# A change to a kernel

A Trainium2 kernel in raw Bass. Each change is traced through the code before it is run; then its result is given, and at the end why.

## The inputs

From the reference program:

~~~python
D_MODEL = 1024
BATCH = 1
SEQ = 512
DEPTH = 2
DEC_BATCH = 1
DEC_SEQ = 256
PAST_LEN = 128
GRID_W = 64
NORM_EPS = 1e-6
GLA_HEADS = 4
GLA_DK = 64
GLA_DV = 128
GLA_RANK = 16
GLA_GATE_NORM = 16.0
GLA_CHUNK = 64
FNET_GROUPS = 4
FNET_GW = 128
ATTN_HEADS = 8
KV_HEADS = 2
HEAD_DIM = 128
ROPE_THETA = 10000.0
Q_BLOCK = 128
FFN_HIDDEN = -(-8 * D_MODEL // (3 * 256)) * 256
AB_IN = 2 * GLA_HEADS * GLA_DK + 2 * GLA_HEADS * GLA_DV + 2 * GLA_RANK + FNET_GROUPS * FNET_GW
AB_OUT = GLA_HEADS * GLA_DV + FNET_GROUPS * FNET_GW
C_IN = (ATTN_HEADS + 2 * KV_HEADS) * HEAD_DIM
kernel_name = 'hybrid_gla_fnet_axial_gqa_encoder'
_drawn_inputs = setup_inputs
def setup_inputs(seed: int = 0) -> dict:
    key = jax.random.key(seed)
    ks = jax.random.split(key, 24)
    ne = (DEPTH + 1) // 2
    no = DEPTH // 2
    f32 = jnp.float32
    def nrm(k, shape, scale):
        return jax.random.normal(k, shape, f32) * scale
    def gain(k, shape):
        return 1.0 + 0.01 * jax.random.normal(k, shape, f32)
    return {
        'x_prompt': nrm(ks[0], (BATCH, SEQ, D_MODEL), 1.0),
        'x_sample': nrm(ks[1], (DEC_BATCH, DEC_SEQ, D_MODEL), 1.0),
        'ab_norm': gain(ks[2], (ne, D_MODEL)),
        'ab_w_in': nrm(ks[3], (ne, D_MODEL, AB_IN), D_MODEL ** -0.5),
        'gla_up_f': nrm(ks[4], (ne, GLA_RANK, GLA_HEADS * GLA_DK), GLA_RANK ** -0.5),
        'gla_bias_f': nrm(ks[5], (ne, GLA_HEADS * GLA_DK), 0.1),
        'gla_up_b': nrm(ks[6], (ne, GLA_RANK, GLA_HEADS * GLA_DK), GLA_RANK ** -0.5),
        'gla_bias_b': nrm(ks[7], (ne, GLA_HEADS * GLA_DK), 0.1),
        'gla_out_norm': gain(ks[8], (ne, GLA_DV)),
        'ab_w_out': nrm(ks[9], (ne, AB_OUT, D_MODEL), AB_OUT ** -0.5),
        'c_norm': gain(ks[10], (no, D_MODEL)),
        'c_w_in': nrm(ks[11], (no, D_MODEL, C_IN), D_MODEL ** -0.5),
        'c_q_norm': gain(ks[12], (no, HEAD_DIM)),
        'c_k_norm': gain(ks[13], (no, HEAD_DIM)),
        'c_w_out': nrm(ks[14], (no, ATTN_HEADS * HEAD_DIM, D_MODEL), (ATTN_HEADS * HEAD_DIM) ** -0.5),
        'ffn_norm': gain(ks[15], (DEPTH, D_MODEL)),
        'ffn_w_gate': nrm(ks[16], (DEPTH, D_MODEL, FFN_HIDDEN), D_MODEL ** -0.5),
        'ffn_w_up': nrm(ks[17], (DEPTH, D_MODEL, FFN_HIDDEN), D_MODEL ** -0.5),
        'ffn_w_down': nrm(ks[18], (DEPTH, FFN_HIDDEN, D_MODEL), FFN_HIDDEN ** -0.5),
    }
def setup_inputs(seed=0):
    import zlib
    import numpy as np
    out = dict(_drawn_inputs(seed))
    spreads = {}
    factors = {'ab_norm': 5.455,
     'gla_bias_f': 4.393,
     'gla_bias_b': 4.549,
     'gla_out_norm': 8.0,
     'c_norm': 8.0,
     'c_q_norm': 23.482,
     'c_k_norm': 8.0,
     'ffn_norm': 5.987}
    for name, (base, spread) in spreads.items():
        noise = np.random.default_rng([zlib.crc32(name.encode()), seed]).standard_normal(out[name].shape)
        drawn = base * np.exp(spread * noise) if base else spread * noise
        out[name] = __import__('jax').numpy.asarray(drawn.astype(out[name].dtype))
    for name, factor in factors.items():
        out[name] = (out[name] * factor).astype(out[name].dtype)
    return out
~~~

## The kernel

This version passes the check below. Parts that the changes do not touch are left out, as marked.

~~~python
from contextlib import ExitStack
import itertools
import numpy as np
import concourse.bass as bass
import concourse.mybir as mybir
from concourse.alu_op_type import AluOpType as ALU
ACT = mybir.ActivationFunctionType
F32 = mybir.dt.float32
F32R = mybir.dt.float32r
AX = mybir.AxisListType
P = 128
D = 1024
KT = D // P
SEQ, DEC = 512, 256
TOK = SEQ + DEC
TT = TOK // P
HALF = TOK // 2
HT = TT // 2
EPS = 1e-6
HEADS, DK, DV, RANK, CHUNK = 4, 64, 128, 16, 64
NCH = TOK // CHUNK
GATE_NORM = 16.0
FG, FW = 4, 128
AH, KVH, HD = 8, 2, 128
FFN = 2816
FT = FFN // P
CHUNKS = (4, 6, 6, 6)
assert sum(CHUNKS) == FT
# ... lines 29 to 37 left out
EARLY_KT = (AH - 3, AH - 2, AH - 2)
EARLY_UNITS = len(EARLY_KT)
C_UNITS = ([("k", j, (AH + j) * HD) for j in range(KVH)] + [("v", j, (AH + KVH + j) * HD) for j in range(KVH)]
           + [("q", j, j * HD) for j in range(AH)] + [("o", j, j * P) for j in range(EARLY_UNITS)])
QK = [(n, kind, j) for n, (kind, j, _) in enumerate(C_UNITS) if kind in "qk"]
QUARTERS = 4
LOAD_BANKS = 3
PRODUCTS = 7
SEGMENTS = [("load", KT), ("ab", len(AB_UNITS)), ("fnet", 4), ("ab_out", KT)]
for _l in range(2):
    if _l:
        SEGMENTS += [("c", len(C_UNITS)), ("c_out", KT)]
    for _c, _t in enumerate(CHUNKS):
        SEGMENTS += [(f"gate_up{_l}{_c}", PRODUCTS * _t), (f"down{_l}{_c}", KT)]
BASE, _n = {}, 0
for _name, _k in SEGMENTS:
# ... lines 54 to 59 stand in the diff
COUNTED = []
_half, _holds, _turns, _free, _order, _pairs = 0, [None] * 4, [0] * 4, [None] * 4, [0, 1], 0
def _load(slots):
    slot = min((s for s in _order if s in slots), key=_order.index)
# ... lines 64 to 68 left out
def _item(n, halves):
# ... lines 70 to 72 left out
    before = [_holds[(_half + j) % 4] for j in range(halves)]
    FREED_BY[n] = max((b for b in before if b is not None), default=None)
    PREP.setdefault(FREED_BY[n], []).append(n)
# ... lines 76 to 78 left out
for _name, _k in SEGMENTS:
    if _name.startswith("gate_up"):
        for _i in range(_k // PRODUCTS):
            _first = _pairs % FT == 0
            if _first:
                _order[:] = [s for s in _order if s < 2] + [2, 3]
            _both = [_load((0, 1, 2, 3)) for _ in range(2)]
            for _j in range(PRODUCTS):
                _m = BASE[_name] + PRODUCTS * _i + _j
                _item(_m, 1)
                RAW_AT[_m], PAIR_OF[_m] = _both, (_pairs, _j)
            for _slot, _ in _both:
                _free[_slot] = _m
            _pairs += 1
    elif _name != "load":
        for _j in range(_k):
            _m = BASE[_name] + _j
            _item(_m, 2)
            RAW_AT[_m] = [_load((0, 1, 2, 3) if _name.startswith("down") else (0, 1))]
            _free[RAW_AT[_m][0][0]] = _m
    COUNTED += [not _name.startswith("gate_up") and _name != "fnet"] * _k
CHAIN = {"ab": 0, "o": 1, "ffn0": 1 + HEADS, "c": 2 + HEADS, "qk": 3 + HEADS, "ffn1": 3 + HEADS + len(QK)}
# ... lines 101 to 103 left out
HK = KT // 2
H_LO = [[(c, k)] for k in range(HK) for c in (0, 6)]
for _k in range(HK - 2):
    H_LO += [[(1, _k)], [(3, _k), (4, _k)], [(5, _k)], [(2, _k)]]
H_LO += [[(1, HK - 2)], [(3, HK - 2), (4, HK - 2)]]
H_LO += [[(5, HK - 2)], [(2, HK - 2)], [(1, HK - 1)], [(3, HK - 1)], [(4, HK - 1)], [(5, HK - 1)], [(2, HK - 1)]]
H_HI = H_LO[:2 * KT + 4] + [[(1, HK - 1)], [(3, HK - 1)], [(4, HK - 1)], [(2, HK - 1)], [(5, HK - 1)]]
H_READY = {part: n + 1 for n, parts in enumerate(H_LO) for part in parts}
H_SPLIT = {part: n + 1 for n, parts in enumerate(H_HI) for part in parts}
H_PARTS = len(H_LO)
H_FULL, N_SUMS = KT + 1, 4 * HK
# ... lines 115 to 118 left out
STATES = ([(c, c + 1, c == a) for a, b in SEQS for c in range(a, b - 1)],
          [(c, c - 1, c == b - 1) for a, b in SEQS for c in range(b - 1, a, -1)])
NS = len(STATES[0])
ORDER = [[(m, 1 + max(i for i, (_, nxt, _) in enumerate(STATES[d]) if nxt // 2 == m)) for m in tiles]
         for d, tiles in enumerate(((0, 1, 2, 3, 4, 5), (3, 2, 1, 0, 5, 4)))]
assert TT == 6 and SEQ == 4 * P
FIRSTS = ({a for a, _ in SEQS}, {b - 1 for _, b in SEQS})
STEPS, ITEMS, LAST_STEP = [], [], []
for _h in range(AH):
    for _s, _len in ((0, SEQ), (SEQ, DEC)):
        for _q in range(_len // P):
            STEPS.append((len(ITEMS), _h, _s, _len, _q))
        ITEMS.append((_h, _s, _len))
        LAST_STEP.append(len(STEPS) - 1)
HEAD_STEPS = len(STEPS) // AH
# ... lines 134 to 136 left out
UNIT_OF = [n for n, _, _ in QK]
TURN_LOADS = 4
LAG = 3
for _n, (_kind, _j, _) in enumerate(C_UNITS):
    if _kind == "v":
        _put(8 * (_n + 1) + 2, "values_turn", _j)
for _i, (_n, _kind, _j) in enumerate(QK):
    _at = 8 * (_n + 1)
    if _kind == "q":
        for _r in range(HEAD_STEPS):
            _t = _j * HEAD_STEPS + _r
            _put(_at + 11 + _r + LAG, "flip", _t)
            if _t in LAST_STEP:
                _put(_at + 13 + _r + LAG, "values", LAST_STEP.index(_t))
                _put(_at + 14 + _r + LAG, "result", LAST_STEP.index(_t))
for _i, (_n, _kind, _j) in enumerate(QK):
# ... lines 153 to 171 left out
def trunk_kernel(nc, x_prompt, x_sample, ab_w_in, ab_w_out, c_w_in, c_w_out, w_gate, w_up, w_down,
                 columns, up_pad, tables, rope, dft, y_prompt, y_sample):
    ctx = ExitStack()
    with ctx:
# ... lines 176 to 205 left out
        minus = at("minus", [2, HK], fresh(2 * HK * 4))
        middle = at("middle", [FG, 2, 2], fresh(FG * 4 * 4))
# ... lines 208 to 213 left out
        T_AT = [Treg + j * KB3 for j in (2, 3, 4, 5, 1, 0)]
# ... lines 215 to 222 left out
        f_ab = at("f_ab", [FG, TOK], Dreg)
# ... lines 224 to 235 left out
        wave = at("wave", [2, FG, TT, FW], A, F32R)
# ... lines 237 to 244 left out
        raw_more = at("w_raw_more", [2, KT, P], B + 2 * max(CHUNKS) * KB3)
        raws = [raw[:, 0, :, :], raw[:, 1, :, :], raw_more[:, 0, :, :], raw_more[:, 1, :, :]]
        hpair = at("h_pair", [PRODUCTS, HK, 2, HALF], A, F32R)
        assert A + PRODUCTS * HK * 2 * HALF * 4 <= T_AT[4] + KB3 - HK * P * 4
        wsum = [at("w_sum0", [HK, P], T_AT[4] + KB3 - HK * P * 4), at("w_sum1", [HK, P], upw_at)]
# ... lines 250 to 276 left out
        def sem(name):
            return ctx.enter_context(nc.semaphore(name))
        x_landed = [sem(f"x_landed{j}") for j in range(QUARTERS)]
        ident_landed, columns_landed, up_landed = sem("ident_landed"), sem("columns_landed"), sem("up_landed")
        rope_landed = sem("rope_landed")
        weights_landed = [sem(f"weights_landed{j}") for j in range(4)]
        hi_split, lo_split = sem("hi_split"), sem("lo_split")
# ... lines 284 to 290 stand in the diff
        y_scaled = sem("y_scaled")
        sq_ready, sq_summed, sum_zeroed = sem("sq_ready"), sem("sq_summed"), sem("sum_zeroed")
        colsum_done, root_done, inv_done = sem("colsum_done"), sem("root_done"), sem("inv_done")
        bc_done, bc_read = sem("bc_done"), sem("bc_read")
# ... lines 295 to 307 left out
        kv_done, kv_added, state_sum = sem("kv_done"), sem("kv_added"), sem("state_sum")
# ... lines 309 to 311 left out
        mixed_hi, mixed_lo = sem("mixed_hi"), sem("mixed_lo")
# ... lines 313 to 315 left out
        silu_done, prod_done, act_hi, act_lo = sem("silu_done"), sem("prod_done"), sem("act_hi"), sem("act_lo")
        qk_sq, turn_landed, turn_scaled, rope_gained = sem("qk_sq"), sem("turn_landed"), sem("turn_scaled"), sem("rope_gained")
        qk_cos, qk_sum, qk_hi, qk_lo = sem("qk_cos"), sem("qk_sum"), sem("qk_hi"), sem("qk_lo")
        s_done, s_max, s_neg, s_exp, s_inv, s_norm = (sem("s_done"), sem("s_max"), sem("s_neg"), sem("s_exp"),
                                                      sem("s_inv"), sem("s_norm"))
        pT_done, pT_read, pv_done, pv_hi, pv_lo = (sem("pT_done"), sem("pT_read"), sem("pv_done"), sem("pv_hi"),
                                                   sem("pv_lo"))
        input_passed = sem("input_passed")
        y_turned, y_first, y_second = sem("y_turned"), sem("y_first"), sem("y_second")
        y_stored = sem("y_stored")
        def flip_bank(j):
            return misc_ps[:, 2, :] if j % 2 == 0 else unit_ps[:, 1, 0, :]
# ... lines 328 to 335 stand in the diff
            if i < 2 * FG - 1:
                eng.wait_ge(wave_done, i + 1)
            else:
                eng.wait_ge(unit_done, BASE["fnet"] + 1)
# ... lines 340 to 344 left out
        def token_product(eng, part, g):
            if part and g < 2:
                eng.wait_ge(y_done, FG - 1 + 2)
            elif not part and g < FG - 1:
# ... lines 349 to 353 left out
        def _(sp):
            for part in range(QUARTERS):
                features = slice(part * D // QUARTERS, (part + 1) * D // QUARTERS)
                for tiles, source in ((slice(0, SEQ // P), x_prompt), (slice(SEQ // P, TT), x_sample)):
                    sp.dma_start(x_tok[:, tiles, features],
                                 source[:, features].rearrange("(m p) d -> p m d", p=P)).then_inc(x_landed[part], 16)
            turn = itertools.count()
            def free_slot():
                slot, end = LOADS[next(turn)]
                if end is not None:
                    sp.wait_ge(lo_split, end - KT + 1)
                return slot
            def weights(src, kt):
# ... lines 367 to 372 stand in the diff
                    sp.wait_ge(qk_sum, i)
                for quarter in range(4):
                    to, of = quarter * HD // 4, (quarter ^ 1) * HD // 4
                    sp.dma_start(T[0][to:to + HD // 4, :], T[2 + i % 2][of:of + HD // 4, :]).then_inc(turn_landed, 16)
            assert free_slot() == RAW_AT[BASE["ab"]][0][0] == 0
            for n, (_, _, c) in enumerate(AB_UNITS[1:]):
                weights(ab_w_in[:, c:c + P], KT)
            for j in range(4):
                slot = free_slot()
                sp.dma_start(raws[slot], dft[j].rearrange("p (k n) -> p k n", k=KT)).then_inc(weights_landed[slot], 16)
            for j in range(KT):
                weights(ab_w_out[:, j * P:(j + 1) * P], KT)
            for layer in range(2):
                if layer:
                    for n, (kind, _, c) in enumerate(C_UNITS):
# ... lines 388 to 393 left out
                    for n in range(KT):
                        if len(C_UNITS) + n - TURN_LOADS in UNIT_OF:
                            turn_head(UNIT_OF.index(len(C_UNITS) + n - TURN_LOADS))
                        first = EARLY_KT[n] if n < EARLY_UNITS else 0
                        weights(c_w_out[first * P:, n * P:(n + 1) * P], KT - first)
                first = 0
                for c, tiles in enumerate(CHUNKS):
                    for i in range(tiles):
                        if c == 0 and i == 1:
# ... lines 403 to 408 stand in the diff
            assert next(turn) == len(LOADS)
            def store(rows, tiles, sl):
                sp.dma_start(rows.rearrange("(m p) d -> p m d", p=P), y_tok[:, tiles, sl]).then_inc(y_stored, 16)
            for n in range(KT):
                sl = slice(n * P, (n + 1) * P)
                sp.wait_ge(y_first, n + 1)
                if n == KT - 1:
                    store(y_prompt[0:HALF, sl], slice(0, HT), sl)
                sp.wait_ge(y_second, n + 1)
# ... lines 418 to 422 left out
            sp.wait_ge(y_stored, 16 * (2 * KT + 1))
        @block.tensor
        def _(pe):
# ... lines 426 to 429 left out
            def linear(n, slot, pair, kt, waits, middle=None, ready=None, passed=None):
                pe.wait_ge(lo_split, n - KT + 1)
# ... lines 432 to 446 left out
            def linear_halves(n, slot, pair, kt, waits):
                pe.wait_ge(lo_split, n - KT + 1)
# ... lines 449 to 476 left out
            def gate_ranks(k):
                n = BASE["ab"]
                pe.wait_ge(lo_split, n - KT + 1)
# ... lines 480 to 497 left out
            def turn_keys(d, t):
# ... lines 499 to 501 left out
                elif d and t == 0:
                    pe.wait_ge(state_sum, NS)
# ... lines 504 to 546 left out
            def keys_values(d, i):
                c = STATES[d][i][0]
                rows = slice(c % 2 * CHUNK, (c % 2 + 1) * CHUNK)
                if i >= 2:
                    pe.wait_ge(state_sum, NS * d + i - 1)
# ... lines 552 to 577 left out
            def tile_output(d, r):
                m, states = ORDER[d][r]
                pe.wait_ge(att_masked, TT * d + r + 1)
                pe.wait_ge(state_sum, NS * d + states)
# ... lines 582 to 625 left out
            for i in range(2 * FG):
                g, b, part = i // 2, i % 4, i % 2
                if i == 0:
                    pe.wait_ge(lo_split, n - KT + 1)
                    pe.wait_ge(folded, FOLDS * FG)
                    pe.wait_ge(att_masked, 2 * TT)
                    pe.wait_ge(state_sum, 2 * NS)
# ... lines 633 to 642 left out
                last.then_inc(unit_done if i == 2 * FG - 1 else wave_done, 1)
            for h in (0, 1):
                broadcast_head(h)
            pe.wait_ge(wave_lo, 2 * FG)
            for j in range(2):
                n = BASE["fnet"] + 1 + j
                pe.wait_ge(lo_split, n - KT + 1)
# ... lines 650 to 660 left out
            pe.wait_ge(lo_split, n - KT + 1)
# ... lines 662 to 674 left out
            def product(n, combined, bank, starts):
                half = HALF_AT[n]
                pe.wait_ge(lo_split, n - KT + 1)
                for k in range(HK):
                    if PAIR_OF[n][0] % FT == 0:
                        pe.wait_ge(hp_lo, H_PARTS * (PAIR_OF[n][0] // FT) + H_READY[combined, k])
# ... lines 681 to 736 left out
            def ffn(layer, pair):
                done = FT * layer
                for c, tiles in enumerate(CHUNKS):
# ... lines 740 to 759 left out
                    pe.wait_ge(lo_split, n - KT + 1)
                    pe.wait_ge(gate_scaled, 2 * (done - 1))
                    pe.wait_ge(c11_sum, done)
                    pe.wait_ge(act_lo, done - 1)
                    down_tiles(0, 0, tiles - 1)
                    pe.wait_ge(lo_split, n - KT + 2)
                    pe.wait_ge(c21_sum, done)
                    pe.wait_ge(gate_scaled, 2 * done)
                    if c == 0:
                        down_tiles(1, 0, tiles - 1)
                        pe.wait_ge(act_lo, done)
                        down_tiles(0, tiles - 1, tiles)
                        down_tiles(1, tiles - 1, tiles)
                    else:
                        pe.wait_ge(act_lo, done)
                        down_tiles(0, tiles - 1, tiles)
                        down_tiles(1, 0, tiles)
                    for j in range(2, KT):
                        pe.wait_ge(lo_split, n - KT + j + 1)
# ... lines 779 to 804 left out
            def attention_scores(j):
                _, h, s0, ln, qt = STEPS[j]
                pe.wait_ge(qk_lo, KVH + h + 1)
# ... lines 808 to 814 left out
            def flip(j):
# ... lines 816 to 823 left out
                last.then_inc(pT_done, 1)
# ... lines 825 to 834 left out
            def between(slot):
                for what, i in PLAN.get(slot, ()):
                    if what == "sums":
                        head_sums(i)
                    elif what == "broadcast":
                        broadcast(CHAIN["qk"] + i)
                    elif what == "scores":
                        attention_scores(i)
                    elif what == "flip":
                        flip(i)
                    elif what == "values":
                        values(i)
                    elif what == "values_turn":
# ... lines 848 to 855 left out
            for j, (kind, _, _) in enumerate(C_UNITS):
                n = BASE["c"] + j
                pe.wait_ge(lo_split, n - KT + 1)
# ... lines 859 to 884 left out
            for j in range(KT):
                n = BASE["c_out"] + j
                first = EARLY_KT[j] if j < EARLY_UNITS else 0
                (linear if j < KT - 1 else linear_halves)(n, n % 2, pairB[:, first:, :, :], KT - first,
# ... lines 889 to 891 left out
        def _(act):
            act.dma_start(tab[:, :, :], tables.rearrange("p (a b) -> p a b", a=3)).then_inc(ident_landed, 16)
            act.dma_start(cols[:, :], columns).then_inc(columns_landed, 16)
            act.dma_start(raws[0][:, :, 0:2 * RANK], ab_w_in[:, C_L:C_L + 2 * RANK].rearrange(
                "(k p) n -> p k n", p=P)).then_inc(weights_landed[0], 16)
            act.dma_start(upw[0:2 * RANK, :, :], up_pad.rearrange("p (a b) -> p a b", a=4)).then_inc(up_landed, 16)
            def split_hi(n):
                if FREED_BY[n] is not None:
                    act.wait_ge(unit_done, FREED_BY[n] + 1)
                if n not in PAIR_OF:
                    slot, turn = RAW_AT[n][0]
                    act.wait_ge(weights_landed[slot], 16 * turn)
                    if n == BASE["fnet"]:
                        act.activation(turns[:, 0, :], raws[slot][:, 0, :], ACT.Copy).then_inc(hi_split, 1)
# ... lines 906 to 908 left out
                    act.activation(unit_hi(n)[:, 0:tiles, 0:used], raws[slot][:, 0:tiles, 0:used],
                                   ACT.Copy).then_inc(hi_split, 1)
                    return
                (q, j), source = PAIR_OF[n], product_source(n)
                if j in (0, 1, 5):
# ... lines 914 to 920 stand in the diff
                    split_hi(m)
            def finish(f, n_read, r, gain, pair, tile, odd):
                if not isinstance(f, int) or f >= 2:
                    act.wait_ge(sq_summed, f - 1)
# ... lines 925 to 937 left out
            def decays(dt):
# ... lines 939 to 946 left out
                end = slice(CHUNK - 1, TOK, CHUNK) if d == 0 else slice(0, TOK, CHUNK)
                act.activation(dec[:, dt, :], gcum[:, dt, end], ACT.Exp, scale=1.0 / GATE_NORM).then_inc(decay_ready, 1)
# ... lines 949 to 962 left out
            for j, (kind, k, _) in enumerate(AB_UNITS):
# ... lines 964 to 991 left out
            for m in range(TT):
# ... lines 993 to 997 left out
                elif m in (3, 4):
                    keys_turned(1, m - 3)
            for r, (m, _) in enumerate(ORDER[1]):
                act.wait_ge(o_read, TT + r + 1)
                if r == 0:
                    act.wait_ge(folded, FOLDS * FG)
# ... lines 1004 to 1007 left out
            for i in range(2 * FG):
# ... lines 1009 to 1027 left out
            def squared(layer, f):
                r = 2 * layer + 1
                act.wait_ge(sq_summed, KT * r + f)
                if f == 0:
                    act.wait_ge(colsum_done, CHAIN["c" if layer else "ab"] + 1)
                    if layer:
                        act.wait_ge(pv_done, len(ITEMS))
                        act.wait_ge(pT_done, len(STEPS))
# ... lines 1036 to 1038 left out
            def part_hi(combined, f, source):
                act.activation(hpair[:, combined, f % HK, 0, :], source, ACT.Copy).then_inc(hp_hi, 1)
            def project(seg, layer):
                full, sums, parts = H_FULL * layer, N_SUMS * layer, H_PARTS * layer
                first, second = slice(0, HALF), slice(HALF, TOK)
                for f in range(KT):
# ... lines 1045 to 1065 left out
                    act.wait_ge(n_ready, sums + HK + 3 * k + 2)
                    act.activation(hpair[:, 3:5, k, 0, :], nsum[:, :, :], ACT.Copy).then_inc(hp_hi, 1)
                    squared(layer, f)
                    act.wait_ge(n_ready, sums + HK + 3 * k + 3)
# ... lines 1070 to 1078 left out
                act.wait_ge(n_ready, sums + HK + 3 * k + 2)
# ... lines 1080 to 1086 left out
                act.wait_ge(n_ready, sums + HK + 3 * k + 3)
# ... lines 1088 to 1106 left out
            def ffn(layer, acts, nxt):
                done = FT * layer
                for c, tiles in enumerate(CHUNKS):
                    for i in range(tiles):
# ... lines 1111 to 1138 left out
                        if i < tiles - 1:
                            first_kept(layer, q + 1, n + PRODUCTS)
# ... lines 1141 to 1143 left out
                    out_projection(f"down{layer}{c}", *(nxt if c == len(CHUNKS) - 1 and nxt else ()))
# ... lines 1145 to 1150 left out
            def head_root(i):
# ... lines 1152 to 1154 left out
                if QK[i][1] == "q":
# ... lines 1156 to 1160 left out
            def head_hi(i):
                if QK[i][1] == "k":
# ... lines 1163 to 1165 left out
                pair = kpair[:, QK[i][2]] if QK[i][1] == "k" else pairB[:, QK[i][2]]
                act.activation(pair[:, 0, :], T[4][:, :], ACT.Copy).then_inc(qk_hi, 1)
            def exponentials(j):
                _, h, s0, ln, qt = STEPS[j]
                act.wait_ge(s_neg, j + 1)
                if j >= 3:
                    act.wait_ge(pT_done, j - 2)
# ... lines 1173 to 1175 left out
            def flipped(j):
                a, _, _, ln, qt = STEPS[j]
                act.wait_ge(pT_done, j + 1)
# ... lines 1179 to 1186 left out
            def gained_ropes(kind, turn):
                act.wait_ge(rope_landed, 16 * turn)
                for part, col in enumerate((COL[kind + "n"], COL[kind + "n_turned"])):
# ... lines 1190 to 1193 left out
            for slot in range(SLOTS):
# ... lines 1195 to 1203 left out
                for what, i in PLAN.get(slot, ()):
                    if what == "sums":
                        head_root(i)
                    elif what == "split":
                        head_hi(i)
                    elif what == "scores":
                        exponentials(i)
                    elif what == "values":
                        result_hi(i)
                    elif what == "values_turn":
# ... lines 1214 to 1220 left out
        def _(dve):
            def split_lo(n):
                dve.wait_ge(hi_split, n - KT + 1)
                if n not in PAIR_OF:
                    if n == BASE["fnet"]:
                        dve.tensor_copy(turns[:, 1, :], raws[RAW_AT[n][0][0]][:, 1, :]).then_inc(lo_split, 1)
                        return
                    tiles, used = DEPTH.get(n, KT), 2 * RANK if n == BASE["ab"] else P
                    dve.tensor_tensor(unit_lo(n)[:, 0:tiles, 0:used], raws[RAW_AT[n][0][0]][:, 0:tiles, 0:used],
                                      unit_hi(n)[:, 0:tiles, 0:used].bitcast(F32), ALU.subtract).then_inc(lo_split, 1)
# ... lines 1231 to 1257 stand in the diff
                       else cols[:, bass.ds(COL[gain] + tile, 1)])
                dve.scalar_tensor_tensor(pair[:, tile, 1, :], x[:, tile, :], col, pair[:, tile, 0, :].bitcast(F32),
                                         ALU.mult, ALU.subtract).then_inc(h_lo, 1)
# ... lines 1261 to 1282 left out
            for layer in range(2):
                dve.tensor_scalar(minus[:, layer, :], cols[:, COL[f"ffn{layer}"]:COL[f"ffn{layer}"] + HK], -1.0, None,
# ... lines 1285 to 1296 left out
            def fourier_input(g, n):
                if g < 2:
                    dve.wait_ge(vT_done, HEADS)
                elif g < FG - 1:
                    dve.wait_ge(folded, FOLDS * (g - 1))
                dve.tensor_tensor(two(f_tile[g][:, :]), ups(n), rstd[:, :, :], ALU.mult).then_inc(unit_read, 1)
            def fold(g, n):
                f = f_tile[g]
                dve.wait_ge(unit_read, reads(n))
                for s0, ln in ((0, SEQ), (SEQ, DEC)):
                    first, mirrored = f[:, s0 + 1:s0 + ln // 2], f[:, s0 + ln - 1:s0 + ln // 2:-1]
                    for odd, op in enumerate((ALU.add, ALU.subtract)):
                        to = s0 + odd * ln // 2
                        dve.tensor_tensor(f_ab[:, g, to + 1:to + ln // 2], first, mirrored, op).then_inc(folded, 1)
# ... lines 1311 to 1315 left out
            for j, (kind, k, _) in enumerate(AB_UNITS):
# ... lines 1317 to 1322 left out
                elif kind == "q":
                    dve.scalar_tensor_tensor(two(q_ab[:, k, :]), ups(n), DK ** -0.5, rstd[:, :, :], ALU.mult,
                                             ALU.mult).then_inc(unit_read, 1)
                elif kind == "v":
# ... lines 1327 to 1329 left out
                elif kind == "f":
# ... lines 1331 to 1337 left out
                if j in (2, 3):
                    d = j - 2
                    for dt in (2 * d, 2 * d + 1):
                        dve.wait_ge(z_done, dt + 1)
                        bank = 2 * (dt % 2)
                        dve.tensor_scalar(two(gcum[:, dt, :]), misc_ps[:, bank:bank + 2, 0:HALF],
                                          cols[:, COL["bias"] + dt:COL["bias"] + dt + 1], None, ALU.add).then_inc(z_read, 1)
                if j in (3, 5):
                    d = (j - 3) // 2
                    for dt in (2 * d, 2 * d + 1):
# ... lines 1348 to 1354 left out
                        dve.tensor_tensor_scan(gcum[:, dt, ::step], reset[:, d, ::step], T[5][:, ::step], 0.0, ALU.mult,
                                               ALU.add).then_inc(gate_summed, 1)
# ... lines 1357 to 1364 left out
            def next_state(d, i):
                c, nxt, first = STATES[d][i]
                dve.wait_ge(kv_done, NS * d + i + 1)
                kv = misc_ps[:, i % 2, 0:2 * P].rearrange("p (t e) -> p t e", t=2)
                decay = dec[:, 2 * d:2 * d + 2, c].unsqueeze(2).to_broadcast([P, 2, P])
                if not first:
                    dve.wait_ge(state_sum, NS * d + i)
                    dve.tensor_tensor(kv_sum[:, :, :], kv, state[:, c, :, :], ALU.add).then_inc(kv_added, 1)
                    dve.wait_ge(kv_added, sum(not f for _, _, f in (STATES[0] + STATES[1])[0:NS * d + i + 1]))
                    kv = kv_sum[:, :, :]
                dve.tensor_tensor(state[:, nxt, :, :], kv, decay, ALU.mult).then_inc(state_sum, 1)
# ... lines 1376 to 1380 left out
            def both_directions(r):
# ... lines 1382 to 1385 left out
                dve.tensor_tensor(o, unit_ps[:, 0, r % 2, :].rearrange("p (h i) -> p h i", h=HEADS), o,
                                  ALU.add).then_inc(o_read, 1)
# ... lines 1388 to 1398 left out
            dve.wait_ge(folded, FOLDS * (FG - 1))
# ... lines 1400 to 1426 left out
            def head_out(h):
# ... lines 1428 to 1432 left out
                dve.tensor_tensor(pairB[:, h, 1, :], t[:, :], pairB[:, h, 0, :].bitcast(F32),
                                  ALU.subtract).then_inc(mixed_lo, 1)
            dve.wait_ge(o_gated, TT)
            for i in range(2 * FG):
# ... lines 1437 to 1444 left out
            for part, (s0, ln) in enumerate(((0, SEQ), (SEQ, DEC))):
                if part:
                    ahead(BASE["fnet"] + 3)
                for g in range(FG):
                    dve.wait_ge(mixed_hi, HEADS + FG * part + (g | part) + 1)
                    dve.tensor_tensor(pairB[:, HEADS + g, 1, s0:s0 + ln], sample_bank(g) if part else misc_ps[:, g, :],
                                      pairB[:, HEADS + g, 0, s0:s0 + ln].bitcast(F32), ALU.subtract).then_inc(mixed_lo, 1)
            def part_lo(count, combined, f, source):
                dve.wait_ge(hp_hi, count)
                dve.tensor_tensor(hpair[:, combined, f % HK, 1, :], source, hpair[:, combined, f % HK, 0, :].bitcast(F32),
                                  ALU.subtract).then_inc(hp_lo, 1)
            def project(seg, layer):
                full, sums, parts = H_FULL * layer, N_SUMS * layer, H_PARTS * layer
                gains = COL[f"ffn{layer}"]
                first, second = slice(0, HALF), slice(HALF, TOK)
                def square_summed(f):
# ... lines 1461 to 1463 left out
                    dve.tensor_tensor(sumsq[:, :], sumsq[:, :], T[2][:, :], ALU.add).then_inc(sq_summed, 1)
                def lo(combined, f, source):
                    part_lo(parts + H_SPLIT[combined, f % HK], combined, f, source)
                def differences(f):
                    k, tile = f - HK, T[f % 2]
# ... lines 1469 to 1472 left out
                    dve.wait_ge(n_ready, sums + HK + 3 * k + 1)
                    dve.scalar_tensor_tensor(nsum[:, 0, :], x[:, k, first], minus[:, layer, k:k + 1], nsum[:, 1, :],
                                             ALU.mult, ALU.add).then_inc(n_ready, 1)
                def fourth(f):
                    k = f - HK
                    dve.wait_ge(n_ready, sums + HK + 3 * k + 2)
                    if k:
                        dve.wait_ge(hp_lo, parts + H_READY[5, k - 1])
                    dve.tensor_tensor(T[3][:, first], T[f % 2][:, first], nsum[:, 0, :], ALU.add).then_inc(n_ready, 1)
                dve.wait_ge(minus_ready, 2)
                for f in range(KT - 1):
                    n = BASE[seg] + f
                    dve.wait_ge(unit_done, n + 1)
                    dve.tensor_tensor(two(x[:, f, :]), ups(n), two(x[:, f, :]), ALU.add).then_inc(unit_read, 1)
                    ahead(n)
                    dve.wait_ge(h_full, full + f + 1)
                    if f < HK:
                        dve.tensor_tensor(T[3][:, second], T[0][:, first], T[0][:, second], ALU.subtract).then_inc(n_ready, 1)
                        lo(0, f, T[0][:, first])
# ... lines 1492 to 1496 left out
                    lo(1, f, T[f % 2][:, first])
                    dve.wait_ge(hp_hi, parts + H_SPLIT[3, f - HK])
                    dve.tensor_tensor(hpair[:, 3:5, f - HK, 1, :], nsum[:, :, :], hpair[:, 3:5, f - HK, 0, :].bitcast(F32),
                                      ALU.subtract).then_inc(hp_lo, 1)
                    fourth(f)
                    if f < KT - 2:
                        lo(5, f, T[3][:, first])
# ... lines 1504 to 1507 left out
                dve.tensor_tensor(x[:, f, first], unit_ps[:, n % 2, 0, 0:HALF], x[:, f, first], ALU.add).then_inc(x_half, 1)
                lo(5, f - 1, T[3][:, first])
                lo(2, f - 1, T[(f - 1) % 2][:, second])
                lo(1, f, T[f % 2][:, first])
                square_summed(f - 1)
                dve.wait_ge(unit_done, n + 1)
                dve.tensor_tensor(x[:, f, second], unit_ps[:, n % 2, 1, 0:HALF], x[:, f, second], ALU.add).then_inc(unit_read, 1)
                split_lo(PREP[n][0])
# ... lines 1516 to 1525 stand in the diff
                square_summed(f)
            def first_copied(f):
                dve.wait_ge(y_turned, 2 * f + 1)
                dve.tensor_copy(y_tok[:, 0:HT, f * P:(f + 1) * P],
                                misc_ps[:, 2 * (f % 2), 0:HALF].rearrange("p (m e) -> p m e", m=HT)).then_inc(y_first, 1)
            def last_tile(n):
                f, units = KT - 1, 2 * KT * len(CHUNKS)
                for h in range(2):
# ... lines 1534 to 1543 left out
                    dve.tensor_tensor(x[:, f, tokens], x[:, f, tokens], T[1][:, tokens], ALU.add).then_inc(
                        unit_read if h else x_half, 1)
                first_copied(KT - 1)
            def down(layer, c, q, r=None, gain=None, pair=None):
                stored = layer == 1 and c == len(CHUNKS) - 1
                for f in range(KT):
# ... lines 1550 to 1556 left out
                    else:
                        dve.wait_ge(act_lo, q + 1)
                    dve.tensor_tensor(two(T[1][:, :]), down_banks(layer, f), rstd[:, :, :], ALU.mult).then_inc(
                        y_scaled, 1)
                    dve.wait_ge(y_scaled, KT * (len(CHUNKS) * layer + c) + f + 1)
                    dve.tensor_tensor(x[:, f, :], x[:, f, :], T[1][:, :], ALU.add).then_inc(unit_read, 1)
# ... lines 1563 to 1572 left out
            def ffn(layer, acts, nxt):
                done = FT * layer
                def tile_lo(q, i):
                    dve.wait_ge(act_hi, q + 1)
                    dve.tensor_tensor(acts[:, i, 1, :], T[1][:, :], acts[:, i, 0, :].bitcast(F32),
                                      ALU.subtract).then_inc(act_lo, 1)
                for c, tiles in enumerate(CHUNKS):
                    for i in range(tiles):
                        q, n = done + i, BASE[f"gate_up{layer}{c}"] + PRODUCTS * i
# ... lines 1582 to 1586 left out
                        dve.wait_ge(unit_done, n + 2)
                        if q % FT == 0:
                            dve.wait_ge(hp_lo, H_PARTS * (layer + 1))
                        dve.tensor_tensor(T[0][:, 0:HALF], T[3][:, HALF:], banks[:, cb, 0:HALF], ALU.add).then_inc(c11_sum, 1)
# ... lines 1591 to 1596 stand in the diff
                        if q % FT == 0:
                            inverse(CHAIN[f"ffn{layer}"])
                        ahead(n + 4)
                        if q % FT == 0:
# ... lines 1601 to 1618 left out
                    down(layer, c, done - 1, *(nxt if c == len(CHUNKS) - 1 and nxt else ()))
            project("ab_out", 0)
            ffn(0, pairB, (2, "c", pairA))
            def evacuate_half(j, half):
                n, (kind, k, _) = BASE["c"] + j, C_UNITS[j]
# ... lines 1624 to 1627 left out
                elif kind == "o":
                    done = dve.tensor_tensor(x[:, k, half * HALF:(half + 1) * HALF], ps,
                                             x[:, k, half * HALF:(half + 1) * HALF], ALU.add)
# ... lines 1631 to 1638 left out
            def head_inverse(i):
                g = CHAIN["qk"] + i
                if QK[i][1] == "k":
# ... lines 1642 to 1644 left out
                dve.reciprocal(q_scale[:, QK[i][2], :], root[:, g % 2, :]).then_inc(inv_done, 1)
            def turned(i):
                dve.wait_ge(turn_landed, 4 * 16 * (i + 1))
                dve.wait_ge(rope_gained, 2 if QK[i][1] == "k" else 4)
# ... lines 1649 to 1651 left out
                dve.tensor_tensor(T[4][:, :], T[4][:, :], T[0][:, :], ALU.add).then_inc(qk_sum, 1)
                if QK[i][1] == "k":
# ... lines 1654 to 1656 left out
            def largest(j):
                _, h, s0, ln, qt = STEPS[j]
# ... lines 1659 to 1666 left out
            def normalized(j):
                ln = STEPS[j][3]
# ... lines 1669 to 1679 left out
            for slot in range(SLOTS):
# ... lines 1681 to 1683 left out
                elif slot % 8 == 4 and j < len(C_UNITS):
                    evacuate_half(j, 0)
                for what, i in PLAN.get(slot, ()):
                    if what == "sums":
                        head_inverse(i)
                    elif what == "turn":
                        turned(i)
                    elif what == "scores":
                        largest(i)
                    elif what == "softmax":
                        normalized(i)
                    elif what == "result":
# ... lines 1696 to 1701 left out
        def _(pool):
            def squares(r, g_last):
# ... lines 1704 to 1707 left out
                for f in range(KT):
# ... lines 1709 to 1711 left out
                    pool.tensor_tensor(sumsq[:, :], sumsq[:, :], tile[:, :], ALU.add).then_inc(sq_summed, 1)
# ... lines 1713 to 1721 left out
            for e in range(2):
                if e:
                    pool.wait_ge(qpad_zeroed, 1)
                pool.memset(qpad[e * DK:(e + 1) * DK, 1 - e:HEADS:2, :], 0.0).then_inc(qpad_zeroed, 1)
# ... lines 1726 to 1731 stand in the diff
            pool.wait_ge(h_lo, KT * 2)
            load_ropes()
            for i, (n, kind, k) in enumerate(QK):
                pair = kpair[:, k] if kind == "k" else pairB[:, k]
# ... lines 1736 to 1738 left out
                pool.wait_ge(unit_read, reads(BASE["c"] + n))
                pool.wait_ge(rope_gained, 2 if kind == "k" else 4)
                if i:
                    pool.wait_ge(qk_lo, i)
# ... lines 1743 to 1748 stand in the diff
    same = (i[:, None] // CHUNK) == (i[None, :] // CHUNK)
    forward = same & (i[:, None] <= i[None, :])
    backward = same & (i[:, None] >= i[None, :])
    return np.concatenate([ident, forward, backward], axis=1).astype(np.float32)
# ... lines 1753 to 1812 left out
~~~

## The check

Each version is built for the chip and then run in the instruction-level simulator with its race detector on. The run must end, and the outputs must be finite and agree with the reference within bounds. A version can fail by a data race, a semaphore race, a deadlock, NaN or inf, wrong values, a read of memory that it has not written, or a refusal by the build. The simulator fills memory that was never written with NaN and refuses most reads of bytes that still belong to an earlier tile.

## Change 1, to the kernel above

~~~diff
--- before.py
+++ after.py
@@ -54,6 +54,7 @@
     BASE[_name] = _n
     _n += _k
 FNET_END = BASE["ab_out"]
+PAIR_AT = [BASE[f"gate_up{_l}{_c}"] + PRODUCTS * _i for _l in range(2) for _c, _t in enumerate(CHUNKS) for _i in range(_t)]
 DEPTH = {BASE[f"down{_l}{_c}"] + _j: _t for _l in range(2) for _c, _t in enumerate(CHUNKS) for _j in range(KT)}
 HALF_AT, FREED_BY, PREP, RAW_AT, LOADS = {}, {}, {}, {}, []
 PAIR_OF = {}
@@ -284,7 +285,9 @@
         unit_done, unit_read = sem("unit_done"), sem("unit_read")
         h_hi, h_lo = sem("h_hi"), sem("h_lo")
         h_squared = sem("h_squared")
-        sums_ready = sem("sums_ready")
+        sum_landed = [sem(f"sum_landed{j}") for j in range(2)]
+        up_added, gate_added, tops_added, ups_added, all_added = (sem("up_added"), sem("gate_added"), sem("tops_added"),
+                                                                  sem("ups_added"), sem("all_added"))
         h_full, n_ready, hp_hi, hp_lo = sem("h_full"), sem("n_ready"), sem("hp_hi"), sem("hp_lo")
         p1_kept, u2_kept, p7_kept = sem("p1_kept"), sem("u2_kept"), sem("p7_kept")
         c11_sum, c21_sum, c22_sum, gate_scaled = sem("c11_sum"), sem("c21_sum"), sem("c22_sum"), sem("gate_scaled")
@@ -328,8 +331,9 @@
         values_bank = unit_ps[:, 1, 1, :]
         def product_source(n):
             (gate, _), (up, _) = RAW_AT[n]
-            return (raws[gate][:, 0:HK, :], raws[gate][:, HK:, :], wsum[1][:, :, :], raws[gate][:, 0:HK, :],
-                    wsum[0][:, :, :], raws[up][:, HK:, :], wsum[1][:, :, :])[PAIR_OF[n][1]]
+            q, j = PAIR_OF[n]
+            return (raws[gate][:, 0:HK, :], raws[gate][:, HK:, :], wsum[q % 2][:, :, :], raws[gate][:, 0:HK, :],
+                    raws[up][:, 0:HK, :], raws[up][:, HK:, :], wsum[q % 2][:, :, :])[j]
         def keys_banks(t):
             return misc_ps[:, 2 * t:2 * t + 2, :]
         def wave_product(eng, i):
@@ -367,6 +371,16 @@
                 slot = free_slot()
                 sp.dma_start(raws[slot][:, 0:kt, :], src.rearrange("(k p) n -> p k n", p=P)).then_inc(
                     weights_landed[slot], 16)
+            def first_sum(q, src):
+                if q == 0:
+                    sp.wait_ge(mixed_lo, HEADS + 2 * FG)
+                    sp.wait_ge(state_sum, 2 * NS)
+                elif q == FT:
+                    sp.wait_ge(qk_lo, len(QK))
+                    sp.wait_ge(pT_done, len(STEPS))
+                if q >= 2:
+                    sp.wait_ge(lo_split, PAIR_AT[q - 2] + PRODUCTS - KT)
+                sp.dma_start(wsum[q % 2][:, :, :], src.rearrange("(k p) n -> p k n", p=P)).then_inc(sum_landed[q % 2], 16)
             def turn_head(i):
                 sp.wait_ge(unit_read, reads(BASE["c"] + UNIT_OF[i]))
                 if i:
@@ -403,6 +417,8 @@
                             sp.wait_ge(unit_done, BASE[f"gate_up{layer}0"])
                         for mat in (w_gate, w_up):
                             weights(mat[layer][:, (first + i) * P:(first + i + 1) * P], KT)
+                        first_sum(FT * layer + first + i,
+                                  w_up[layer][0:HK * P, (first + i) * P:(first + i + 1) * P])
                     for j in range(KT):
                         weights(w_down[layer][first * P:(first + tiles) * P, j * P:(j + 1) * P], tiles)
                     first += tiles
@@ -914,7 +930,7 @@
                     slot, turn = RAW_AT[n][j == 5]
                     act.wait_ge(weights_landed[slot], 16 * turn)
                 else:
-                    act.wait_ge(sums_ready, 4 * q + {2: 2, 3: 3, 4: 1, 6: 4}[j])
+                    act.wait_ge({2: gate_added, 3: tops_added, 4: ups_added, 6: all_added}[j], 16 * (q + 1))
                 act.activation(whi[:, HALF_AT[n], :, :], source, ACT.Copy).then_inc(hi_split, 1)
             def ahead(n):
                 for m in PREP.get(n, ()):
@@ -1231,27 +1247,9 @@
                     return
                 dve.tensor_tensor(wlo[:, HALF_AT[n], :, :], product_source(n), whi[:, HALF_AT[n], :, :].bitcast(F32),
                                   ALU.subtract).then_inc(lo_split, 1)
-            def weight_sums(n):
-                q, j = PAIR_OF[n]
-                (gate, _), (up, turn) = RAW_AT[n]
-                if j == 1:
-                    dve.wait_ge(weights_landed[up], 16 * turn)
-                    dve.tensor_tensor(wsum[0][:, :, :], raws[up][:, 0:HK, :], raws[up][:, HK:, :], ALU.add).then_inc(sums_ready, 1)
-                    dve.wait_ge(sums_ready, 4 * q + 1)
-                    dve.tensor_tensor(wsum[1][:, :, :], wsum[0][:, :, :], raws[gate][:, 0:HK, :], ALU.add).then_inc(sums_ready, 1)
-                elif j == 2:
-                    dve.wait_ge(sums_ready, 4 * q + 2)
-                    dve.tensor_tensor(raws[gate][:, 0:HK, :], raws[gate][:, 0:HK, :], raws[up][:, 0:HK, :], ALU.add).then_inc(
-                        sums_ready, 1)
-                elif j == 5:
-                    dve.wait_ge(sums_ready, 4 * q + 3)
-                    dve.wait_ge(lo_split, n - KT)
-                    dve.tensor_tensor(wsum[1][:, :, :], wsum[1][:, :, :], raws[gate][:, HK:, :], ALU.add).then_inc(sums_ready, 1)
             def ahead(n):
                 for m in PREP.get(n, ()):
                     split_lo(m)
-                    if m in PAIR_OF:
-                        weight_sums(m)
             def gain_lo(f, gain, pair, tile):
                 dve.wait_ge(h_hi, f + 1)
                 col = (cols[:, COL[gain] + tile:COL[gain] + tile + 1] if isinstance(tile, int)
@@ -1516,10 +1514,8 @@
                 dve.wait_ge(h_full, full + f + 2)
                 differences(f)
                 lo(3, f, nsum[:, 0, :])
-                weight_sums(PREP[n][0])
                 lo(4, f, nsum[:, 1, :])
                 split_lo(PREP[n][1])
-                weight_sums(PREP[n][1])
                 fourth(f)
                 lo(5, f, T[3][:, first])
                 lo(2, f, T[f % 2][:, second])
@@ -1591,6 +1587,8 @@
                         ahead(n + 1)
                         ahead(n + 2)
                         ahead(n + 3)
+                        if q:
+                            dve.wait_ge(act_lo, q)
                         dve.wait_ge(p7_kept, q + 1)
                         dve.wait_ge(unit_done, n + 5)
                         dve.tensor_tensor(T[1][:, HALF:], T[3][:, 0:HALF], banks[:, xb, 0:HALF], ALU.subtract).then_inc(c22_sum, 1)
@@ -1726,6 +1724,44 @@
             pool.wait_ge(att_done, TT)
             keys(2)
             keys(3)
+            def weight_sums(layer):
+                def slots(q):
+                    return RAW_AT[PAIR_AT[q]]
+                def with_lower_up(q):
+                    up, turn = slots(q)[1]
+                    pool.wait_ge(weights_landed[up], 16 * turn)
+                    pool.wait_ge(sum_landed[q % 2], 16 * (q // 2 + 1))
+                    pool.dma_start(wsum[q % 2][:, :, :], raws[up][:, HK:, :], accum_op=ALU.add).then_inc(up_added, 16)
+                def with_upper_gate(q):
+                    gate, turn = slots(q)[0]
+                    pool.wait_ge(weights_landed[gate], 16 * turn)
+                    pool.wait_ge(up_added, 16 * (q + 1))
+                    pool.dma_start(wsum[q % 2][:, :, :], raws[gate][:, 0:HK, :], accum_op=ALU.add).then_inc(gate_added, 16)
+                def upper_parts(q):
+                    (gate, _), (up, _) = slots(q)
+                    pool.wait_ge(gate_added, 16 * (q + 1))
+                    pool.wait_ge(lo_split, PAIR_AT[q] - KT + 1)
+                    pool.dma_start(raws[gate][:, 0:HK, :], raws[up][:, 0:HK, :], accum_op=ALU.add).then_inc(tops_added, 16)
+                def up_parts(q):
+                    up, _ = slots(q)[1]
+                    pool.wait_ge(tops_added, 16 * (q + 1))
+                    pool.dma_start(raws[up][:, 0:HK, :], raws[up][:, HK:, :], accum_op=ALU.add).then_inc(ups_added, 16)
+                def all_parts(q):
+                    gate, _ = slots(q)[0]
+                    pool.wait_ge(lo_split, PAIR_AT[q] + 2 - KT + 1)
+                    pool.dma_start(wsum[q % 2][:, :, :], raws[gate][:, HK:, :], accum_op=ALU.add).then_inc(all_added, 16)
+                first, end = FT * layer, FT * (layer + 1)
+                with_lower_up(first)
+                with_upper_gate(first)
+                for q in range(first, end):
+                    upper_parts(q)
+                    if q + 1 < end:
+                        with_lower_up(q + 1)
+                    up_parts(q)
+                    all_parts(q)
+                    if q + 1 < end:
+                        with_upper_gate(q + 1)
+            weight_sums(0)
             squares(2, CHAIN["ffn0"])
             def load_ropes():
                 pool.dma_start(ropes[:, :, :], rope.rearrange("p (a t) -> p a t", a=2)).then_inc(rope_landed, 16)
@@ -1743,6 +1779,7 @@
                 pool.tensor_tensor(T[4][:, :], T[2 + i % 2][:, :], ropes[:, 0, :], ALU.mult).then_inc(qk_cos, 1)
                 pool.wait_ge(qk_hi, i + 1)
                 pool.tensor_tensor(pair[:, 1, :], T[4][:, :], pair[:, 0, :].bitcast(F32), ALU.subtract).then_inc(qk_lo, 1)
+            weight_sums(1)
 def _tables():
     ident = np.eye(P)
     i = np.arange(P)
~~~

### Trace

1. The hunks, in order.
 - `PAIR_AT`: first item index of each of the 22+22 pairs.
 - `sums_ready` is replaced by `sum_landed[0..1]`, `up_added`, `gate_added`, `tops_added`, `ups_added`, `all_added`.
 - `product_source`: j=2 and j=6 read `wsum[q % 2]`; j=4 reads `raws[up][:, 0:HK, :]`.
 - SP gains `first_sum`, a DMA of the upper up rows into `wsum[q % 2]`, called after each pair's two `weights`.
 - ACT `split_hi`: j=2,3,4,6 wait on the new semaphores.
 - DVE loses `weight_sums`, in `ahead` and in `project`.
 - DVE gains `dve.wait_ge(act_lo, q)` before the `c22_sum` write of T[1].
 - Pool gains `weight_sums(layer)`, accumulating DMAs, called before `squares(2, ...)` and at its end.

2. Are the sums the same numbers? Old: `wsum[0]` = up_top+up_bot (j=4), `wsum[1]` = that + gate_top (j=2), gate_top+up_top (j=3), and `wsum[1]` + gate_bot (j=6). New: wsum is up_top from DRAM, then += up_bot, then += gate_top (j=2). `upper_parts` makes gate_top+up_top (j=3). `up_parts` makes up_top+up_bot in place (j=4). `all_parts` adds gate_bot (j=6). The values agree.

3. Are the operands legal? The accumulating DMAs are issued from Pool, fp32 to fp32, SBUF to SBUF. The Trainium skill's DMA page ties accumulation during a DMA to SWDGE, which is GpSimd. It also warns that an accumulate beside another access of the same bytes loses writes, so each one needs its predecessor's semaphore.

4. Does each accumulate have that wait? `with_lower_up` waits `sum_landed[q % 2]` at 16*(q//2+1): q=0 gives 16, q=2 gives 32. `with_upper_gate` waits `up_added` 16*(q+1). `upper_parts` waits `gate_added` (gate_top has been read) and `lo_split` at PAIR_AT[q]-KT+1 (j=0 split, so both readers of gate_top are done). `up_parts` waits `tops_added`. `all_parts` waits the split of j=2. Each semaphore's next increment comes only after the earlier one was consumed. No unordered accumulate appears here.

5. Is `wsum` overwritten too early? `first_sum` for q>=2 waits `lo_split` at PAIR_AT[q-2]+PRODUCTS-KT, which is item j=6 of pair q-2, the last reader. For q=0, `mixed_lo` and `state_sum` stand before the write into T[4]'s tail; for q=22, `qk_lo` and `pT_done` do. Further users of that tail lie on lines left out.

6. Which waits left with the DVE block? The wait on `weights_landed[up]` is covered for the j=5 split, because ACT's j=5 wait precedes its `hi_split`; for j=4, ACT's wait on `ups_added` does it. The self-wait `lo_split, n - KT` left too; `act_lo, q` orders tile q-1's work before T[1] is rewritten. The body of `tile_lo` increments `act_lo` on DVE itself; its call for q-1 is on a line left out.

7. Can the Pool program block? In order, for each q: `upper_parts(q)`, `with_lower_up(q + 1)`, `up_parts(q)`, `all_parts(q)`, `with_upper_gate(q + 1)`. So the waits of `with_lower_up(q + 1)`, on pair q+1's up weights and on its `sum_landed`, come before pair q's j=4 and j=6 sums are issued. Question: does SP ever need pair q finished before it loads pair q+1?

8. First trip, q=0. Pair 1 is loaded after `sp.wait_ge(unit_done, BASE[f"gate_up{layer}0"])`, so after all `ab_out` products. Those need no sums, and the tail of `project` needs at most j=2 and j=3 of pair 0, issued before the block. `first_sum(1)` has no lo_split wait. Pool passes and then issues `up_parts(0)`.

9. Middle trip inside a chunk, q=2. Pair 3 uses slots freed by pair 1, and `first_sum(3)` waits for pair 1's last split. Pair 1's sums were issued by the end of its own trip, before this one. Passes.

10. Chunk boundary, q=3: `CHUNKS = (4, 6, 6, 6)`, so pair 3 is the last of chunk 0. The test is `if q + 1 < end`, with 4 < 22, so Pool calls `with_lower_up(4)` before `up_parts(3)`. It waits `weights_landed[up]` at pair 4's own turn, and `sum_landed[0]` at 16*(4//2+1)=48, the third DMA of that parity, which is `first_sum(4)`.

11. What does SP do before pair 4? After chunk 0's four pairs it runs `for j in range(KT): weights(w_down...)`, eight loads, and only then the pairs of chunk 1. Each `weights` takes `free_slot()`, which waits `lo_split` at end-KT+1, where `end` is the last item of the slot's previous user. There are four slots; pairs 2 and 3 hold them. Two down loads can use pair 2's slots. With the slots rotated, the third takes a slot of pair 3, whose `_free` is pair 3's j=6. The rotation line inside `_load` is left out, but it does not matter: eight loads into four slots must reuse a slot whose end is either pair 3's j=6 or a down item, and down items are counted in `lo_split` after pair 3's j=6.

12. Does pair 3's j=6 get split? ACT's `split_hi` for j=4 waits `ups_added` 16*4, given only by `up_parts(3)`; j=6 waits `all_added` 64, given only by `all_parts(3)`. Both sit on Pool behind `with_lower_up(4)`. DVE's `split_lo` waits `hi_split` in item order, so `lo_split` stops after pair 3's j=3.

13. The loop: Pool waits for pair 4's weights and `sum_landed[0]` >= 48. SP cannot issue these until a down load gets a slot. That needs `lo_split` through pair 3's j=6. That needs `ups_added` 64 and `all_added` 64 from Pool. No other line increments either. The cycle holds on every schedule. It would recur at the later chunk ends inside a layer, q=9 and q=15; q=21 escapes by the `end` test.

14. Ranking. The arithmetic, the accumulate ordering and the buffer reuse close in the printed lines. The cycle at the end of chunk 0 in layer 0 depends on no timing and comes before any output is stored. The forecast is that the run stops there, with Pool, SP, ACT, DVE and PE waiting.

Verdict before the run: it deadlocks (chance of passing: 4 in 100).

### Result

The version deadlocked.

~~~text
DeadlockException: Deadlock detected!
simulate(): machine quiescent with 8 timeline(s) still parked — deadlock:
  Core 0: ACT waits for PL, PL waits for SP, SP waits for DVE, DVE waits for ACT.
  Core 0: ACT is stuck at I-11680 (Activation, kernel.py:934): ups_added (Sem124) is 48 and must be >= 64. PL I-17351 (DMACopy, kernel.py:1748) would add 16, but comes 2 instructions after I-17348, where PL is stuck; 40 more instructions would add to it.
  Core 0: PL is stuck at I-17348 (EventSemaphore, just before kernel.py:1734): weights_landed0 (Sem108) is 288 and must be >= 320. SP I-209 (DMACopy, kernel.py:372) would add 16, but comes 3 instructions after I-203, where SP is stuck; 45 more instructions would add to it.
  Core 0: SP is stuck at I-203 (DMACopy, kernel.py:372): lo_split (Sem113) is 54 and must be >= 57. DVE I-14525 (TensorTensor, kernel.py:1248) would add 1, but DVE is stuck at it; 369 more instructions would add to it.
  Core 0: DVE is stuck at I-14525 (TensorTensor, kernel.py:1248): hi_split (Sem112) is 54 and must be >= 55. ACT I-11680 (Activation, kernel.py:934) would add 1, but ACT is stuck at it; 369 more instructions would add to it.
  Core 0: PE is stuck at I-3053 (EventSemaphore, just before kernel.py:700): u2_kept (Sem131) is 3 and must be >= 4. ACT I-11686 (Activation, kernel.py:1141) would add 1, but comes 4 instructions after I-11680, where ACT is stuck; 40 more instructions would add to it.
~~~

## Trying a fix

Steps 10 to 13 found it: Pool waits in `with_lower_up(4)` with `weights_landed0` at 288 of 320, ahead of `up_parts(3)`. ACT therefore sees `ups_added` 48 of 64, DVE `hi_split` 54 of 55, and SP `lo_split` 54 of 57. Pair q's sums must precede that wait.

~~~diff
--- before.py
+++ after.py
@@ -1756,9 +1756,8 @@
                 for q in range(first, end):
                     upper_parts(q)
-                    if q + 1 < end:
-                        with_lower_up(q + 1)
                     up_parts(q)
                     all_parts(q)
                     if q + 1 < end:
+                        with_lower_up(q + 1)
                         with_upper_gate(q + 1)
             weight_sums(0)
~~~

Pool now issues every sum of pair q before it waits for pair q+1, so SP can free slots at q=3, q=9 and q=15. The two pairs use different `wsum` buffers, and every accumulate keeps its waits. What remains is whatever the deadlock hid: the removed DVE self-waits, the down phases, and the layer 1 reuse of the T[4] tail, whose other users are partly on left-out lines. Success is likely, with that reservation. Chance of passing: 77 in 100.

The patched version passed the check.

The pass confirms that the cycle is gone and that no second fault stood behind it in the simulator; the patched version was not run on a chip. The patch cures the fault, but adds more order than needed. Inside a chunk, `with_lower_up(q + 1)` could stay ahead of `up_parts(q)`, and its earlier issue there is given up. Layer 1 calls the same function, so its chunk ends are mended too.

## Why change 1 failed

Each engine waits in program order, so a wait must not stand ahead of an increment that its own fulfilment needs. The rule comes from the code: Pool issues `weight_sums` as one sequence. Before the change, DVE made the sums in each pair's own items, and they waited only for that pair's own weights, sums and splits. A chip would hang too, by the code; not run.

The trace in hindsight. The forecast was right, and steps 10 to 13, which decided it, hold. Step 14 overstates in saying that the buffer reuse closes in the printed lines, since steps 5 and 6 leave part of it to lines left out. Step 11 left the slot rotation unseen and argued around it; SP's wait for 57 confirms pair 3's j=6 as the blocked slot's end. The patched version passing shows that the simulator found no fault in what steps 5 and 6 left open. The recurrence at q=9 and q=15 was not run.

To carry over. When sums move to an engine that prefetches the next pair's inputs, check at each chunk boundary whether the loader must first place other loads in slots that this pair's still unissued sums have to free.
